# A change to a kernel

A Trainium2 kernel in raw Bass. Each change is traced through the code before it is run; then its result is given, and at the end why.

## The inputs

From the reference program:

~~~python
D_MODEL = 2048
BATCH = 1
SEQ = 512
DEPTH = 1
CTX_LEN = 256
GRID_W = 64
MIX_WIDTH = D_MODEL
A_WIDTH = MIX_WIDTH // 2
A_HEADS = 8
A_HEAD_DIM = A_WIDTH // A_HEADS
A_CHUNK = 128
B_WIDTH = MIX_WIDTH - A_WIDTH
B_HEADS = 8
B_HEAD_DIM = B_WIDTH // B_HEADS
HALF_B = B_HEADS // 2
B_CHUNK = 64
D_FF = 4 * D_MODEL
IN_COLS = 2 * A_WIDTH + 5 * B_WIDTH
EPS = 1e-6
kernel_name = "hybrid_gmlp_hgrn2_dit_layer"
_drawn_inputs = setup_inputs
def setup_inputs(seed: int = 0) -> dict:
    key = jax.random.key(seed)
    ks = jax.random.split(key, 19)
    nrm = jax.random.normal
    d = D_MODEL
    return {
        "x": nrm(ks[0], (BATCH, SEQ, d), jnp.float32),
        "c": nrm(ks[1], (BATCH, d), jnp.float32),
        "ctx": nrm(ks[2], (BATCH, CTX_LEN, d), jnp.float32),
        "c_ctx": nrm(ks[3], (d,), jnp.float32),
        "w_ada": nrm(ks[4], (DEPTH, d, 6 * d), jnp.float32) * d ** -0.5,
        "b_ada": 0.02 * nrm(ks[5], (DEPTH, 6 * d), jnp.float32),
        "norm1_gain": 1.0 + 0.05 * nrm(ks[6], (DEPTH, d), jnp.float32),
        "w_in": nrm(ks[7], (DEPTH, d, IN_COLS), jnp.float32) * d ** -0.5,
        "gmlp_w_s": nrm(ks[8], (DEPTH, A_HEADS, A_CHUNK, A_CHUNK), jnp.float32) * A_CHUNK ** -0.5,
        "gmlp_b_s": 1.0 + 0.05 * nrm(ks[9], (DEPTH, A_HEADS, A_CHUNK), jnp.float32),
        "gmlp_v_gain": 1.0 + 0.05 * nrm(ks[10], (DEPTH, A_HEADS, A_HEAD_DIM), jnp.float32),
        "hgrn_lb_logits": 0.1 * nrm(ks[11], (DEPTH + 1, 2, B_WIDTH), jnp.float32),
        "hgrn_o_gain": 1.0 + 0.05 * nrm(ks[12], (DEPTH, B_HEADS, B_HEAD_DIM), jnp.float32),
        "w_out": nrm(ks[13], (DEPTH, MIX_WIDTH, d), jnp.float32) * MIX_WIDTH ** -0.5,
        "norm2_gain": 1.0 + 0.05 * nrm(ks[14], (DEPTH, d), jnp.float32),
        "w_ff1": nrm(ks[15], (DEPTH, d, D_FF), jnp.float32) * d ** -0.5,
        "w_ff2": nrm(ks[16], (DEPTH, D_FF, d), jnp.float32) * D_FF ** -0.5,
        "final_gain": 1.0 + 0.05 * nrm(ks[17], (d,), jnp.float32),
    }
def setup_inputs(seed=0):
    import zlib
    import numpy as np
    out = dict(_drawn_inputs(seed))
    spreads = {}
    factors = {'ctx': 4.505,
     'c_ctx': 4.182,
     'gmlp_b_s': 3.442,
     'gmlp_v_gain': 3.547,
     'hgrn_lb_logits': 3.096,
     'hgrn_o_gain': 4.019}
    for name, (base, spread) in spreads.items():
        noise = np.random.default_rng([zlib.crc32(name.encode()), seed]).standard_normal(out[name].shape)
        drawn = base * np.exp(spread * noise) if base else spread * noise
        out[name] = __import__('jax').numpy.asarray(drawn.astype(out[name].dtype))
    for name, factor in factors.items():
        out[name] = (out[name] * factor).astype(out[name].dtype)
    return out
~~~

## The kernel

This version passes the check below. Parts that the changes do not touch are left out, as marked.

~~~python
from contextlib import ExitStack
import concourse.bass as bass
from concourse import mybir
F32 = mybir.dt.float32
F32R = mybir.dt.float32r
U8 = mybir.dt.uint8
ACT = mybir.ActivationFunctionType
ALU = mybir.AluOpType
AX = mybir.AxisListType
P = 128
D = 2048
KT = D // P
SEQ, CTX = 512, 256
TT, CT = SEQ // P, CTX // P
HEADS = 8
ROWS, GRID_W = 8, 64
DFF = 8192
BLOCKS = 8
HT = DFF // BLOCKS // P
UNIT = 1024
LEVELS = 7
EPS = 1e-6
KB = 1024
U_CTX_V = 0
U_CTX_HEADS = U_CTX_V + 16
U_V = U_CTX_HEADS + 4 * HEADS
U_HEADS = U_V + 16
U_GU = U_HEADS + 8 * HEADS
U_GV = U_GU + 16
U_OUT = U_GV + 16
U_MLP = U_OUT + 32
UNITS = U_MLP + 32 * BLOCKS
ADA_CHUNKS = 16
STEP_SLOTS = {0: [0, 1], 1: [2], 3: [3], 4: [4], 5: [5], 7: [6], 8: [7], 9: [8], 11: [9], 12: [10], 15: [11]}
def build(nc, ctx_x, x, w_stream, w_ada, cols, small, masks, bs_row, final_row, ws_t, out):
    with ExitStack() as stack:
# ... lines 37 to 39 left out
        def fixed(name, shape, dt=F32):
            n = 1 if dt == U8 else 4
            for s in shape[1:]:
                n *= s
            t = nc.alloc_sbuf_tensor_at(name, shape, dt, offset=where[0])
            where[0] += n + (-n) % 32
            return t
# ... lines 47 to 64 left out
        stat = fixed("stat", [P, 64])
        w0 = where[0]
        assert w0 + 108 * KB <= top, (w0, top)
        def work(name, kb, shape, dt=F32):
            return nc.alloc_sbuf_tensor_at(name, shape, dt, offset=w0 + int(kb * KB))
        C_COL = col[:, 0:32].rearrange("p (k c) -> p k c", c=2)
# ... lines 71 to 73 left out
        VG_COL, OG_COL = col[:, 160:168], col[:, 168:176]
# ... lines 75 to 87 left out
        c_decay = work("c_decay", 94, [P, 2, CTX])
        c_kd = work("c_kd", 96, [P, 2, CTX])
        c_ktok = work("c_ktok", 98, [P, 4, P])
        mask_f32 = work("mask_f32", 100, [P, LEVELS, P])
        s_ctx = work("s_ctx", 100, [P, HEADS, 2, P])
        v_lat = work("v_lat", 0, [P, TT, 1024])
        v_cols = work("v_cols", 16, [P, 2, SEQ])
        mix = work("mix", 16, [P, KT, SEQ])
        q_sb = work("q_sb", 48, [P, SEQ])
        sig = work("sig", 50, [P, 2, SEQ])
        g_sb = work("g_sb", 54, [P, SEQ])
        tot = work("tot", 56, [P, 2, 1024])
        xx = work("xx", 64, [P, 2, SEQ])
        yy = work("yy", 68, [P, 2, SEQ])
        ksum = work("ksum", 72, [P, SEQ])
        score = work("score", 74, [P, TT, P])
        ktok = work("ktok", 76, [P, 6, P])
        state = work("state", 79, [P, 2, 3, P])
        o_norm = work("o_norm", 82, [P, TT, P])
        ada_w = work("ada_w", 85, [P, 2, 2, 512])
        ada_acc = work("ada_acc", 93, [P, 512])
        o_sq = work("o_sq", 95, [P, TT, P])
        gv = work("gv", 0, [P, 2, TT, 512])
        g1_row = work("g1_row", 48, [P, D])
        g2_row = work("g2_row", 56, [P, D])
        g_tmp = work("g_tmp", 64, [P, 2, 512])
        x_res = work("x_res", 68, [P, TT, D])
        ws = work("ws", 100, [P, HEADS, P])
        bs = work("bs", 104, [P, HEADS, P])
        ada_w2 = work("ada_w2", 56, [P, 2, 2, 512])
        ada_acc2 = work("ada_acc2", 8, [P, 512])
        relu_sb = work("relu_sb", 0, [P, 2, SEQ])
        hid_sb = work("hid_sb", 4, [P, 2, SEQ])
        fin_row = work("fin_row", 8, [P, D])
# ... lines 122 to 125 left out
        bank = [stack.enter_context(nc.psum_tensor(f"bank{i}", [P, 512], F32)) for i in range(8)]
        def sem(name):
            return stack.enter_context(nc.semaphore(name))
# ... lines 129 to 135 left out
        lb_step, lb_exp, lb_ready = sem("lb_step"), sem("lb_exp"), sem("lb_ready")
        mask_ready = sem("mask_ready")
        sumsq, root, rstd, normed = sem("sumsq"), sem("root"), sem("rstd"), sem("normed")
        turned, prep_hi, prep_h, prep_lo = sem("turned"), sem("prep_hi"), sem("prep_h"), sem("prep_lo")
        cv_read = sem("cv_read")
        c_scan = sem("c_scan")
        cgate_read, c_step, c_kd_ready = sem("cgate_read"), sem("c_step"), sem("c_kd_ready")
        c_turned, c_ktok_ready, c_state_done, s_ctx_ready = sem("c_turned"), sem("c_ktok_ready"), sem("c_state_done"), sem("s_ctx_ready")
        vt_made, v_turned = sem("vt_made"), sem("v_turned")
        v_read, proj_read = sem("v_read"), sem("proj_read")
        gate_step, scan_ready = sem("gate_step"), sem("scan_ready")
        scores_done, scores_merged, level_ready, tot_ready = sem("scores_done"), sem("scores_merged"), sem("level_ready"), sem("tot_ready")
        k_turned, ktok_ready, kv_done, states_ready = sem("k_turned"), sem("ktok_ready"), sem("kv_done"), sem("states_ready")
        o_done, o_root, o_rstd, o_ready, o_turned, head_out = sem("o_done"), sem("o_root"), sem("o_rstd"), sem("o_ready"), sem("o_turned"), sem("head_out")
        ada_landed = [sem(f"ada_landed{i}") for i in range(2)]
        ada_summed, ada_colsum, mod2_made, mod2_step = sem("ada_summed"), sem("ada_colsum"), sem("mod2_made"), sem("mod2_step")
        row_done, row_read = sem("row_done"), sem("row_read")
        u_read, gv_read = sem("u_read"), sem("gv_read")
        gv_step, gv_root, gv_ready, ws_landed = sem("gv_step"), sem("gv_root"), sem("gv_ready"), sem("ws_landed")
        gv_rstd, mixed_head = sem("gv_rstd"), sem("mixed_head")
        mixed_step, mix_a_ready = sem("mixed_step"), sem("mix_a_ready")
        split_hi, split_lo, x_res_landed = sem("split_hi"), sem("split_lo"), sem("x_res_landed")
        out_done, out_tmp, x_res_ready = sem("out_done"), sem("out_tmp"), sem("x_res_ready")
        relu_made, hid_made, hid_hi_made, hid_ready = sem("relu_made"), sem("hid_made"), sem("hid_hi_made"), sem("hid_ready")
        ff2_done, ff2_tmp, ff2_added = sem("ff2_done"), sem("ff2_tmp"), sem("ff2_added")
# ... lines 161 to 163 left out
        def _(sp):
            for t in range(CT):
                sp.dma_start(ctx_tok[:, t], ctx_x[t * P:(t + 1) * P, :]).then_inc(ctx_landed, 16)
            def load_ada1(i, s, first):
                if not first:
                    sp.wait_ge(ada1_used, 4 * (i - 1) + s + 1)
                sp.dma_start(ada1_w[:, s], w_ada[bass.ds((4 * i + s) * P, P), 0:4096]).then_inc(ada1_landed[s], 16)
            for s in range(4):
                load_ada1(0, s, True)
            with sp.Fori(1, KT // 4) as i:
                for s in range(4):
                    load_ada1(i, s, False)
            def load_unit(q, r, first=False):
                if not first:
                    sp.wait_ge(lo_done, 4 * (q - 1) + r + 1)
                sp.dma_start(raw[:, r], w_stream[bass.ds(4 * q + r, 1)].rearrange("a p n -> (a p) n")).then_inc(raw_landed[r], 16)
            def load_ada2(n, m, dst=ada_w):
                if not (isinstance(n, int) and n == 0 and m < 2):
                    sp.wait_ge(ada_summed, 16 * n + 2 * m - 2)
                src = w_ada[2 * m * P:(2 * m + 2) * P, bass.ds(4096 + 512 * n, 512)]
                sp.dma_start(dst[:, m % 2], src.rearrange("(t p) c -> p t c", p=P)).then_inc(ada_landed[m % 2], 16)
            for r in range(4):
                load_unit(0, r, True)
# ... lines 187 to 233 left out
        def _(pool):
            with pool.Fori(0, UNITS // 4) as q:
                for r in range(4):
                    pool.wait_ge(hi_done, 4 * q + r + 1)
                    pool.tensor_tensor(w_lo[:, r % 2], raw[:, r], w_hi[:, r % 2].bitcast(F32), ALU.subtract).then_inc(lo_done, 1)
        @block.scalar
        def _(act):
            for dst, src in ((col[:], cols), (lbl[:].rearrange("p a b -> p (a b)"), small), (ident[:], masks[0]), ):
                act.dma_start(dst, src).then_inc(small_landed, 16)
            act.dma_start(mask_f32[:], masks[1]).then_inc(small_landed, 16)
            act.wait_ge(small_landed, 64)
            act.activation(cs[:], C_COL, ACT.Silu).then_inc(cs_ready, 1)
            act.wait_ge(lb_step, 2)
            act.activation(lbt[:, 1:3], lbt[:, 1:3], ACT.Exp).then_inc(lb_exp, 1)
            def hi_unit(q, r, static=False):
                if not (static and q == 0 and r < 2):
                    act.wait_ge(unit_used, 4 * q + r - 1)
                act.wait_ge(raw_landed[r], 16 * q + 16)
                act.activation(w_hi[:, r % 2], raw[:, r], ACT.Copy).then_inc(hi_done, 1)
            def hi_next(u0, q, j):
                hi_unit(q + (u0 // 4 + (j + 2) // 4), (j + 2) % 4)
            def roots(n0, count, width, wait_for=True):
                for t in range(count):
                    act.wait_ge(sumsq, n0 + t + 1)
                act.activation(stat[:, n0:n0 + count], stat[:, n0:n0 + count], ACT.Sqrt, bias=stat[:, 63:64], scale=1.0 / width).then_inc(root, 1)
            def prep(n0, count, ntok, hi, s, b):
                for i in range(count):
                    n = n0 + i
                    kt = n % KT
                    act.wait_ge(turned, n + 1)
                    act.activation(hi[:, kt], bank[4 + n % 4][:, 0:ntok], ACT.Identity, bias=b(kt), scale=s(kt)).then_inc(prep_hi, 1)
            act.wait_ge(ones_ready, 2)
            act.wait_ge(ctx_landed, 16 * CT)
            for t in range(CT):
                if t:
                    act.wait_ge(sumsq, t)
                act.activation(x_tok[:, 0], ctx_tok[:, t], ACT.Square, accum_out=stat[:, t:t + 1]).then_inc(sumsq, 1)
            roots(0, CT, D)
            hi_unit(0, 0, True)
# ... lines 273 to 277 left out
            def prep_ctx(n0, count):
                prep(n0, count, CTX, c_hi, lambda k: mod1[:, 1, k, 1:2], lambda k: mod1[:, 0, k, 1:2])
            prep_ctx(0, 6)
            for j in range(16):
# ... lines 282 to 284 left out
                if j in (2, 3, 4, 5):
                    t = j - 2
                    act.wait_ge(x_landed, 16 * TT)
                    if t:
                        act.wait_ge(sumsq, CT + t)
                    act.activation(junk[:], x_tok[:, t], ACT.Square, accum_out=stat[:, 2 + t:3 + t]).then_inc(sumsq, 1)
                if j == 5:
                    roots(2, TT, D)
# ... lines 293 to 299 left out
            def c_ktok_out(h):
                act.wait_ge(c_turned, h + 1)
                act.activation(c_ktok[:], bank[6][:].rearrange("p (a b) -> p a b", b=P), ACT.Copy).then_inc(c_ktok_ready, 1)
            def c_head_act(h, first):
                for j in range(4):
                    hi_next(U_CTX_HEADS, h, j)
                    if j % 2 == 1:
                        d = j // 2
                        act.wait_ge(unit_used, 4 * h + (U_CTX_HEADS + j + 1))
                        if not first:
                            act.wait_ge(c_step, 4 * h)
                        act.activation(c_sig[:, d], bank[d][:, 0:CTX], ACT.Sigmoid).then_inc(cgate_read, 1)
                    if j == 1 and not first:
                        c_ktok_out(h - 1)
# ... lines 314 to 316 left out
            def v_out(i):
                act.wait_ge(v_turned, i + 1)
                act.activation(v_lat[:, :, (4 + i) * P:(5 + i) * P], bank[(0, 1, 2, 4)[i]][:].rearrange("p (c v) -> p c v", v=P), ACT.Copy).then_inc(v_read, 1)
# ... lines 320 to 332 left out
                    act.activation(v_cols[:, i % 2].rearrange("p (c r) -> p c r", r=ROWS), bank[4 + i][:].rearrange("p (r c) -> p c r", c=GRID_W),
                                   ACT.Copy).then_inc(vt_made, 1)
                if j in (12, 14):
                    v_out((j - 12) // 2)
            def scan_act(h, part):
                if part == 0:
                    act.wait_ge(k_turned, h + 1)
                    for d in range(2):
                        act.activation(ktok[:, 3 * d:3 * d + 3], bank[7 - d][:, 0:384].rearrange("p (a b) -> p a b", b=P), ACT.Copy).then_inc(ktok_ready, 1)
                if part == 1:
                    act.wait_ge(o_done, h + 1)
                    for c in range(TT):
                        act.activation(o_sq[:, c], bank[6][:, c * P:(c + 1) * P], ACT.Square, accum_out=stat[:, 16 + c:17 + c]).then_inc(o_root, 1)
                    act.wait_ge(o_root, 5 * h + TT)
                    act.activation(stat[:, 16:20], stat[:, 16:20], ACT.Sqrt, bias=stat[:, 63:64], scale=1.0 / P).then_inc(o_root, 1)
            def permuted(ap, scanned):
                return ap.rearrange("p (r c) -> p c r", c=GRID_W) if scanned else ap
            def straight(ap, scanned):
                return ap.rearrange("p (c r) -> p c r", r=ROWS) if scanned else ap
            def head_act(h, u0, scanned, first, scan_of):
                for j in range(8):
                    hi_next(u0, 2 * h, j)
                    if first and j in (0, 2):
                        v_out(2 + j // 2)
                    if scan_of is not None and j == 4:
# ... lines 358 to 360 left out
                    if j == 1:
                        act.wait_ge(unit_used, 8 * h + (u0 + j + 1))
                        if not first:
                            act.wait_ge(scores_done, 8 * (h - 1) + 1)
                        act.activation(straight(q_sb[:], scanned), permuted(bank[0][:], scanned), ACT.Copy).then_inc(proj_read, 1)
                    if j in (3, 5):
                        d = j // 2 - 1
# ... lines 368 to 389 left out
            def gate_row_out(g, row):
                for c in range(4):
                    act.wait_ge(row_done, 4 * g + c + 1)
                    act.activation(row[:, c * 512:(c + 1) * 512], bank[4 + c][:], ACT.Copy).then_inc(row_read, 1)
            def gv_roots(c):
                act.wait_ge(gv_step, 8 * (c + 1))
                act.activation(stat[:, 20:36], stat[:, 20:36], ACT.Sqrt, bias=stat[:, 63:64], scale=1.0 / P).then_inc(gv_root, 1)
            for j in range(16):
                hi_next(U_GV, 0, j)
# ... lines 399 to 407 left out
            def split(i):
                kt = (i + 8) % KT
                if i == 8:
                    act.wait_ge(mix_a_ready, 4)
                if i == 12:
                    act.wait_ge(mix_a_ready, 8)
                act.activation(h_hi[:, kt], mix[:, kt], ACT.Copy).then_inc(split_hi, 1)
# ... lines 415 to 424 left out
            for t in range(TT):
                act.wait_ge(x_res_ready, 12 + t + 1)
                act.activation(x_norm[:, t], x_res[:, t], ACT.Square, accum_out=stat[:, 6 + t:7 + t]).then_inc(sumsq, 1)
            roots(6, TT, D)
            act.wait_ge(mod2_step, 2)
            prep(2 * KT, KT, SEQ, h_hi, lambda k: mod2[:, 2, k:k + 1], lambda k: mod2[:, 1, k:k + 1])
            act.wait_ge(prep_lo, 3 * KT)
            def hid_act(b, t):
                act.wait_ge(unit_used, 32 * b + (U_MLP + 2 * t + 2))
                if not (isinstance(b, int) and b == 0 and t < 2):
                    act.wait_ge(hid_made, HT * b + t - 1)
                act.activation(relu_sb[:, t % 2], bank[t % 4][:], ACT.Relu).then_inc(relu_made, 1)
                act.wait_ge(hid_made, HT * b + t + 1)
                act.activation(hid_hi[:, t], hid_sb[:, t % 2], ACT.Copy).then_inc(hid_hi_made, 1)
            def mlp_act(b):
                for j in range(32):
                    hi_next(U_MLP, 8 * b, j)
                    if isinstance(b, int) and b == 0 and j == 8:
                        gate_row_out(1, g2_row)
                    if j < 16 and j % 2 == 1:
                        hid_act(b, j // 2)
# ... lines 446 to 453 left out
            for t in range(TT):
                act.wait_ge(ff2_added, 16 * (BLOCKS - 1) + 12 + t + 1)
                act.activation(junk[:], x_res[:, t], ACT.Square, accum_out=stat[:, 10 + t:11 + t]).then_inc(sumsq, 1)
                act.wait_ge(sumsq, 10 + t + 1)
                act.activation(stat[:, 10 + t:11 + t], stat[:, 10 + t:11 + t], ACT.Sqrt, bias=stat[:, 63:64], scale=1.0 / D).then_inc(root, 1)
        @block.vector
        def _(dve):
# ... lines 461 to 476 left out
            dve.tensor_scalar(oml[:], lb[:], -1.0, 1.0, ALU.mult, ALU.add).then_inc(lb_ready, 1)
            def norm_rows(n_root, n0, count, dst, src, n_normed):
                dve.wait_ge(root, n_root)
                dve.reciprocal(stat[:, n0:n0 + count], stat[:, n0:n0 + count]).then_inc(rstd, 1)
                dve.wait_ge(rstd, n_root)
                for t in range(count):
                    dve.tensor_scalar(dst[:, t], src[:, t], stat[:, n0 + t:n0 + t + 1], None, ALU.mult).then_inc(normed, 1)
            def prep(n0, count, ntok, tmp, hi, lo, s, b):
                for i in range(count):
                    n = n0 + i
                    kt = n % KT
                    dve.wait_ge(prep_hi, n + 1)
                    if n >= 2:
                        dve.wait_ge(prep_lo, n - 1)
                    dve.tensor_scalar(tmp[:, n % 2, 0:ntok], bank[4 + n % 4][:, 0:ntok], s(kt), b(kt), ALU.mult, ALU.add).then_inc(prep_h, 1)
                    dve.wait_ge(prep_h, n + 1)
                    dve.tensor_tensor(lo[:, kt], tmp[:, n % 2, 0:ntok], hi[:, kt].bitcast(F32), ALU.subtract).then_inc(prep_lo, 1)
# ... lines 494 to 500 left out
            dve.wait_ge(mod1_ready, 1)
            dve.tensor_scalar(mod1[:, 1], mod1[:, 1], 1.0, None, ALU.add).then_inc(mod1_step, 1)
            dve.wait_ge(mod1_step, 1)
            dve.tensor_tensor(mod1[:, 1], mod1[:, 1], N1_COL.unsqueeze(2).to_broadcast([P, KT, 2]), ALU.mult).then_inc(mod1_step, 1)
# ... lines 505 to 509 left out
            def c_head_dve(h, first):
                for d in range(2):
                    dve.wait_ge(cgate_read, 2 * h + d + 1)
                    if not first:
                        dve.wait_ge(c_kd_ready, 2 * h)
                    dve.tensor_scalar(c_f[:, d], c_sig[:, d], oml[:, d, bass.ds(h, 1)], lb[:, d, bass.ds(h, 1)], ALU.mult, ALU.add).then_inc(c_step, 1)
                    dve.wait_ge(c_step, 4 * h + 2 * d + 1)
                    dve.tensor_scalar(c_k[:, d], c_f[:, d], -1.0, 1.0, ALU.mult, ALU.add).then_inc(c_step, 1)
# ... lines 518 to 526 left out
            def c_state_out(h):
                dve.wait_ge(c_state_done, h + 1)
                dve.tensor_copy(s_ctx[:, bass.ds(h, 1)].rearrange("p a d v -> p (a d v)"), bank[7][:, 0:256]).then_inc(s_ctx_ready, 1)
            dve.wait_ge(ones_ready, 3)
            dve.wait_ge(mask_ready, 1)
# ... lines 532 to 537 left out
            def ada2_part(n, m, w=ada_w, acc=ada_acc):
                dve.wait_ge(ada_landed[m % 2], 64 * n + 16 * (m // 2) + 16)
                for t in range(2):
                    i = 2 * m + t
                    c = cs[:, i, 0:1]
                    if i == 0:
                        dve.tensor_scalar(acc[:], w[:, 0, 0], c, None, ALU.mult).then_inc(ada_summed, 1)
                    else:
                        dve.wait_ge(ada_summed, 16 * n + i)
                        dve.scalar_tensor_tensor(acc[:], w[:, m % 2, t], c, acc[:], ALU.mult, ALU.add).then_inc(ada_summed, 1)
            mod2_flat = mod2[:].rearrange("p g k -> p (g k)")
            def ada2_take(n, b=7):
                dve.wait_ge(ada_colsum, n + 1)
                dve.tensor_tensor(mod2_flat[:, bass.ds(4 * n, 4)], bank[b][:, 508:512], B2_COL[:, bass.ds(4 * n, 4)], ALU.add).then_inc(mod2_made, 1)
            dve.wait_ge(c_kd_ready, 2 * HEADS)
            for n in range(3):
# ... lines 554 to 560 left out
            def totals(lv):
                return tot[:, :, off[lv]:off[lv + 1]]
            def gates(h):
                dve.wait_ge(proj_read, 4 * h + 3)
                for d in range(2):
                    dve.tensor_scalar(tot[:, d, 0:SEQ], sig[:, d], oml[:, d, bass.ds(h, 1)], lb[:, d, bass.ds(h, 1)], ALU.mult, ALU.add).then_inc(gate_step, 1)
                dve.wait_ge(gate_step, 6 * h + 2)
                k = (yy[:, 0], xx[:, 1])
                q = (xx[:, 0], yy[:, 1])
                for d in range(2):
                    dve.tensor_scalar(k[d], tot[:, d, 0:SEQ], -1.0, 1.0, ALU.mult, ALU.add).then_inc(gate_step, 1)
                for d in range(2):
                    dve.tensor_tensor(q[d], q_sb[:], tot[:, d, 0:SEQ], ALU.mult).then_inc(gate_step, 1)
                dve.wait_ge(gate_step, 6 * h + 6)
                dve.tensor_tensor(ksum[:], k[0], k[1], ALU.add).then_inc(scan_ready, 1)
            def merge(h, i):
                b = bank[4 + i % 2][:].rearrange("p (c t) -> p c t", t=P)
                if i == 0:
                    dve.wait_ge(scores_done, 8 * h + 1)
                    dve.tensor_copy(score[:], b).then_inc(scores_merged, 1)
                else:
                    dve.copy_predicated(score[:], mask[:, i - 1].unsqueeze(1).to_broadcast([P, TT, P]), b).then_inc(scores_merged, 1)
            def grow(h, i):
                L = 1 << (i - 1)
                dve.wait_ge(scores_done, 8 * h + i + 1)
                dve.wait_ge(scores_merged, 8 * h + i)
                if i > 1:
                    dve.wait_ge(level_ready, 7 * h + i - 1)
                    dve.wait_ge(tot_ready, 7 * h + i - 1)
                else:
                    dve.wait_ge(scan_ready, h + 1)
                t = totals(i - 1).rearrange("p d (b two) -> p d b two", two=2)
                dve.tensor_tensor(totals(i), t[:, :, :, 0], t[:, :, :, 1], ALU.mult).then_inc(tot_ready, 1)
                for a, half in ((xx, 1), (yy, 0)):
                    a = a[:].rearrange("p d (b two l) -> p d b two l", two=2, l=L)
                    f = t[:, :, :, 1 - half]
                    if L == 1:
                        ins = dve.tensor_tensor(a[:, :, :, half, 0], a[:, :, :, half, 0], f, ALU.mult)
                    else:
                        ins = dve.tensor_tensor(a[:, :, :, half], a[:, :, :, half], f.unsqueeze(3).to_broadcast([P, 2, SEQ // (2 * L), L]), ALU.mult)
                ins.then_inc(level_ready, 1)
            def states(h):
                dve.wait_ge(kv_done, h + 1)
                dve.wait_ge(tot_ready, 7 * h + 7)
                for i in range(3):
                    for d in range(2):
                        c = i if d == 0 else 3 - i
                        before = s_ctx[:, bass.ds(h, 1), d].rearrange("p a v -> p (a v)") if i == 0 else state[:, d, i - 1]
                        if i:
                            dve.wait_ge(states_ready, 6 * h + 2 * (i - 1) + d + 1)
                        slot = c if d == 0 else c - 1
                        dve.scalar_tensor_tensor(state[:, d, i], before, tot[:, d, off[7] + c:off[7] + c + 1],
                                                 bank[7 - d][:, slot * P:(slot + 1) * P], ALU.mult, ALU.add).then_inc(states_ready, 1)
            def o_rows(h):
                dve.wait_ge(o_root, 5 * h + 5)
                dve.reciprocal(stat[:, 16:20], stat[:, 16:20]).then_inc(o_rstd, 1)
                dve.wait_ge(o_rstd, h + 1)
                dve.tensor_tensor(o_norm[:], bank[6][:].rearrange("p (c v) -> p c v", v=P),
                                  stat[:, 16:20].unsqueeze(2).to_broadcast([P, TT, P]), ALU.mult).then_inc(o_ready, 1)
            def head_result(h, scanned):
                dve.wait_ge(o_turned, h + 1)
                dve.wait_ge(proj_read, 4 * h + 4)
                dst = mix[:, bass.ds(h + 8, 1)].rearrange("p a t -> p (a t)")
                src, g = bank[7][:], g_sb[:]
                if scanned:
                    dst, g = (a.rearrange("p (r c) -> p c r", c=GRID_W) for a in (dst, g))
                    src = src.rearrange("p (c r) -> p c r", r=ROWS)
                dve.scalar_tensor_tensor(dst, src, OG_COL[:, bass.ds(h, 1)], g, ALU.mult, ALU.mult).then_inc(head_out, 1)
            def scan_dve(h, scanned, n, then_gates):
                merge(h, 0)
                m = 0
                for i in range(1, LEVELS + 1):
                    grow(h, i)
                    merge(h, i)
                    if i == 2:
                        ada2_take(n - 1)
                    for _ in range((0, 0, 2, 2, 1, 1, 1, 1)[i]):
                        ada2_part(n, m)
                        m += 1
                states(h)
                o_rows(h)
                if then_gates is not None:
                    gates(then_gates)
                head_result(h, scanned)
            gates(0)
            with dve.Fori(1, 5) as h:
                scan_dve(h - 1, False, h + 2, h)
            with dve.Fori(5, HEADS) as h:
                scan_dve(h - 1, True, h + 2, h)
            scan_dve(HEADS - 1, True, 10, None)
            ada2_take(10)
            for m in range(8):
                ada2_part(11, m)
            ada2_take(11)
            dve.wait_ge(mod2_made, 12)
            dve.tensor_scalar(mod2[:, 2], mod2[:, 2], 1.0, None, ALU.add).then_inc(mod2_step, 1)
            dve.wait_ge(mod2_step, 1)
            dve.tensor_tensor(mod2[:, 2], mod2[:, 2], N2_COL, ALU.mult).then_inc(mod2_step, 1)
            rs = stat[:, 20:36].rearrange("p (t h) -> p t h", h=4)
            def gv_squares(c):
                for t in range(TT):
                    n = 8 * c + 2 * t
                    dve.wait_ge(gv_read, 4 * c + t + 1)
                    if n:
                        dve.wait_ge(gv_step, n)
                    dve.tensor_tensor(g_tmp[:, t % 2], gv[:, c, t], gv[:, c, t], ALU.mult).then_inc(gv_step, 1)
                    dve.wait_ge(gv_step, n + 1)
                    dve.tensor_reduce(rs[:, t], g_tmp[:, t % 2].rearrange("p (h d) -> p h d", d=P), AX.X, ALU.add).then_inc(gv_step, 1)
            def gv_norm(c):
                dve.wait_ge(gv_root, c + 1)
                dve.reciprocal(stat[:, 20:36], stat[:, 20:36]).then_inc(gv_rstd, 1)
                dve.wait_ge(gv_rstd, c + 1)
                for t in range(TT):
                    v = gv[:, c, t].rearrange("p (h d) -> p h d", d=P)
                    dve.tensor_tensor(v, v, rs[:, t].unsqueeze(2).to_broadcast([P, 4, P]), ALU.mult).then_inc(gv_ready, 1)
            def mixing(c):
                for i in range(4):
                    h = 4 * c + i
                    dve.wait_ge(mixed_head, h + 1)
                    if i == 0:
                        dve.wait_ge(gv_ready, 4 * c + 4)
                    if h >= 2:
                        dve.wait_ge(mix_a_ready, h - 1)
                    dve.scalar_tensor_tensor(g_tmp[:, i % 2].rearrange("p (n t) -> p n t", t=P), bank[4 * c + i][:].rearrange("p (n t) -> p n t", t=P),
                                             VG_COL[:, h:h + 1], bs[:, h].unsqueeze(1).to_broadcast([P, TT, P]), ALU.mult, ALU.add).then_inc(mixed_step, 1)
                    dve.wait_ge(mixed_step, h + 1)
                    dve.tensor_tensor(mix[:, h], mix[:, h], g_tmp[:, i % 2], ALU.mult).then_inc(mix_a_ready, 1)
# ... lines 688 to 693 left out
            def split(i):
                kt = (i + 8) % KT
                dve.wait_ge(split_hi, i + 1)
                dve.tensor_tensor(h_lo[:, kt], mix[:, kt], h_hi[:, kt].bitcast(F32), ALU.subtract).then_inc(split_lo, 1)
# ... lines 698 to 707 left out
            def first_residual(c):
                for t in range(TT):
                    n = 4 * c + t
                    dve.wait_ge(out_done, 3 * c + t + 1) if t < 3 else dve.wait_ge(unit_used, U_OUT + 8 * (c + 1))
                    if n >= 2:
                        dve.wait_ge(x_res_ready, n - 1)
                    dve.tensor_tensor(g_tmp[:, n % 2], bank[4 * (c % 2) + t][:], g1_row[:, c * 512:(c + 1) * 512], ALU.mult).then_inc(out_tmp, 1)
                    dve.wait_ge(out_tmp, n + 1)
                    dve.tensor_tensor(x_res[:, t, c * 512:(c + 1) * 512], x_res[:, t, c * 512:(c + 1) * 512], g_tmp[:, n % 2], ALU.add).then_inc(x_res_ready, 1)
            def ada2_late(n, m0, m1):
                for m in range(m0, m1):
                    ada2_part(n, m, ada_w2, ada_acc2)
# ... lines 720 to 737 left out
            def hid(b, t):
                dve.wait_ge(relu_made, HT * b + t + 1)
                if not (isinstance(b, int) and b == 0 and t < 2):
                    dve.wait_ge(hid_ready, HT * b + t - 1)
                dve.tensor_tensor(hid_sb[:, t % 2], relu_sb[:, t % 2], relu_sb[:, t % 2], ALU.mult).then_inc(hid_made, 1)
                dve.wait_ge(hid_hi_made, HT * b + t + 1)
                dve.tensor_tensor(hid_lo[:, t], hid_sb[:, t % 2], hid_hi[:, t].bitcast(F32), ALU.subtract).then_inc(hid_ready, 1)
            def second_residual(b, c, t):
                n = 4 * c + t
                dve.wait_ge(ff2_done, 12 * b + (3 * c + t + 1)) if t < 3 else dve.wait_ge(unit_used, 32 * b + (U_MLP + 16 + 4 * (c + 1)))
                if not (isinstance(b, int) and b == 0 and n < 2):
                    dve.wait_ge(ff2_added, 16 * b + n - 1)
                dve.tensor_tensor(g_tmp[:, n % 2], bank[4 * (1 - c % 2) + t][:], g2_row[:, c * 512:(c + 1) * 512], ALU.mult).then_inc(ff2_tmp, 1)
                dve.wait_ge(ff2_tmp, 16 * b + n + 1)
                dve.tensor_tensor(x_res[:, t, c * 512:(c + 1) * 512], x_res[:, t, c * 512:(c + 1) * 512], g_tmp[:, n % 2], ALU.add).then_inc(ff2_added, 1)
            def mlp_dve(b):
                for t in range(HT):
                    hid(b, t)
                if isinstance(b, int) and b == 0:
                    dve.wait_ge(row_read, 8)
                for c in range(4):
                    for t in range(TT):
                        second_residual(b, c, t)
# ... lines 761 to 770 left out
        def _(pe):
# ... lines 772 to 781 left out
            def prep(n0, count, src, ntile, n_normed):
                for i in range(count):
                    n = n0 + i
                    kt = n % KT
                    if n % KT == 0:
                        pe.wait_ge(normed, n_normed)
                    if n >= 4:
                        pe.wait_ge(prep_h, n - 3)
                    for t in range(ntile):
                        mm = pe.transpose(bank[4 + n % 4][:, t * P:(t + 1) * P], src[:, t, kt * P:(kt + 1) * P], ident[:])
                    mm.then_inc(turned, 1)
            pe.wait_ge(mod1_ready, 1)
            prep(0, 6, ctx_tok, CT, CT)
            def tall(r, half, dst, hi, lo, between=(None, None)):
                for k in range(8):
                    if k % 4 == 0 and between[k // 4] is not None:
                        between[k // 4]()
                    kt = 8 * half + k
                    wh, wl = w_hi[:, r % 2, k * P:(k + 1) * P], w_lo[:, r % 2, k * P:(k + 1) * P]
                    pe.matmul(dst, wh, hi[:, kt], start=(kt == 0), stop=False)
                    pe.matmul(dst, wh, lo[:, kt], start=False, stop=False)
                    mm = pe.matmul(dst, wl, hi[:, kt], start=False, stop=(kt == KT - 1))
                return mm
            def wide(r, kts, first, last, banks, hi, lo, tokens, wait_tile=None):
                mms = []
                for k in range(2):
                    if wait_tile is not None:
                        wait_tile(k)
                    for t, b in enumerate(banks):
# ... lines 811 to 818 left out
            def raster(a, kt, t):
                return a[:, kt, t * P:(t + 1) * P]
# ... lines 821 to 831 left out
            def c_turn(h):
                pe.wait_ge(c_kd_ready, 2 * h + 2)
                for d in range(2):
                    for t in range(CT):
                        mm = pe.transpose(bank[6][:, (2 * d + t) * P:(2 * d + t + 1) * P], c_kd[:, d, t * P:(t + 1) * P], ident[:])
                mm.then_inc(c_turned, 1)
            def c_states(h):
                pe.wait_ge(c_ktok_ready, h + 1)
                for d in range(2):
                    for t in range(CT):
                        mm = pe.matmul(bank[7][:, d * P:(d + 1) * P], c_ktok[:, 2 * d + t], v_ctx[:, t, bass.ds(P * h, P)], start=(t == 0), stop=(t == CT - 1))
                mm.then_inc(c_state_done, 1)
            def c_head_pe(h, first):
                for j in range(4):
                    pe.wait_ge(lo_done, 4 * h + (U_CTX_HEADS + j + 1))
                    d = j // 2
                    if j % 2 == 0 and not first:
                        pe.wait_ge(cgate_read, 2 * h - 1 + d)
                    if j == 1 and not first:
                        c_turn(h - 1)
                    if j == 3 and not first:
                        c_states(h - 1)
                    tall(j, j % 2, bank[d][:, 0:CTX], c_hi, c_lo).then_inc(unit_used, 1)
# ... lines 855 to 859 left out
            def ada2_colsum(n, b=7, acc=ada_acc):
                pe.wait_ge(ada_summed, 16 * n + 16)
                for i in range(4):
                    mm = pe.matmul(bank[b][:, 508 + i:509 + i], acc[:, i * P:(i + 1) * P], ones[:, 0:1], start=True, stop=True)
                mm.then_inc(ada_colsum, 1)
            V_BANK = (0, 1, 2, 4)
            def v_turn_pe(i):
                pe.wait_ge(vt_made, i + 1)
                pe.wait_ge(v_read, 4)
                for c in range(TT):
                    mm = pe.transpose(bank[V_BANK[i]][:, c * P:(c + 1) * P], v_cols[:, i % 2, c * P:(c + 1) * P], ident[:])
                mm.then_inc(v_turned, 1)
# ... lines 872 to 880 left out
                else:
                    mm = tall(j % 4, j % 2, bank[4 + i // 2][:], h_hi, h_lo)
                mm.then_inc(unit_used, 1)
                if j in (11, 13, 15):
                    v_turn_pe((j - 11) // 2)
                if j == 1:
                    c_turn(HEADS - 1)
                if j == 3:
                    c_states(HEADS - 1)
                if j == 9:
                    pe.wait_ge(v_read, 4)
                    ada2_colsum(0, 3)
            def half_of(a, i, chunk, second):
                v = a[:, chunk * P:(chunk + 1) * P].rearrange("p (b two l) -> p b two l", two=2, l=1 << (i - 1))
                v = v[:, :, 1 if second else 0]
                return v[:, :, 0] if i == 1 else (v[:, 0] if i == LEVELS else v)
            def step(h, i):
                if i <= LEVELS:
                    b = bank[4 + i % 2]
                    if i == 0:
                        pe.wait_ge(scan_ready, h + 1)
                    if i >= 2:
                        pe.wait_ge(level_ready, 7 * h + i - 1)
                        pe.wait_ge(scores_merged, 8 * h + i - 1)
                    for c in range(TT):
                        whole = slice(c * P, (c + 1) * P)
                        if i == 0:
                            mm = pe.matmul(b[:, whole], ksum[:, whole], q_sb[:, whole], start=True, stop=True)
                        else:
                            pe.matmul(half_of(b, i, c, True), yy[:, 0, whole], half_of(xx[:, 0], i, c, True), start=True, stop=True)
                            mm = pe.matmul(half_of(b, i, c, False), xx[:, 1, whole], half_of(yy[:, 1], i, c, False), start=True, stop=True)
                    mm.then_inc(scores_done, 1)
                elif i == 8:
                    pe.wait_ge(mod2_made, h + 3)
                    pe.wait_ge(level_ready, 7 * h + 7)
                    for c in range(3):
                        pe.transpose(bank[7][:, c * P:(c + 1) * P], yy[:, 0, c * P:(c + 1) * P], ident[:])
                        mm = pe.transpose(bank[6][:, c * P:(c + 1) * P], xx[:, 1, (c + 1) * P:(c + 2) * P], ident[:])
                    mm.then_inc(k_turned, 1)
                elif i == 9:
                    pe.wait_ge(ktok_ready, 2 * h + 2)
                    for c in range(3):
                        pe.matmul(bank[7][:, c * P:(c + 1) * P], ktok[:, c], v_lat[:, c, bass.ds(P * h, P)], start=True, stop=True)
                        mm = pe.matmul(bank[6][:, c * P:(c + 1) * P], ktok[:, 3 + c], v_lat[:, c + 1, bass.ds(P * h, P)], start=True, stop=True)
                    mm.then_inc(kv_done, 1)
                elif i == 10:
                    pe.wait_ge(states_ready, 6 * h + 6)
                    pe.wait_ge(scores_merged, 8 * h + 8)
                    for c in range(TT):
                        whole = slice(c * P, (c + 1) * P)
                        ctx_state = lambda d: s_ctx[:, bass.ds(h, 1), d].rearrange("p a v -> p (a v)")
                        sf = ctx_state(0) if c == 0 else state[:, 0, c - 1]
                        sb = ctx_state(1) if c == 3 else state[:, 1, 2 - c]
                        pe.matmul(bank[6][:, whole], score[:, c], v_lat[:, c, bass.ds(P * h, P)], start=True, stop=False)
                        pe.matmul(bank[6][:, whole], xx[:, 0, whole], sf, start=False, stop=False)
                        mm = pe.matmul(bank[6][:, whole], yy[:, 1, whole], sb, start=False, stop=True)
                    mm.then_inc(o_done, 1)
                else:
                    pe.wait_ge(o_ready, h + 1)
                    for c in range(TT):
                        mm = pe.transpose(bank[7][:, c * P:(c + 1) * P], o_norm[:, c], ident[:])
                    mm.then_inc(o_turned, 1)
            def steps(h, slot):
                if h is None or slot not in STEP_SLOTS:
                    return None
                def run():
                    for i in STEP_SLOTS[slot]:
                        step(h, i)
                return run
# ... lines 950 to 988 left out
            def gate_row(g):
                for c in range(4):
                    for i in range(4):
                        k = 4 * c + i
                        src = mod2[:, 3 * g, k:k + 1].to_broadcast([P, P])
                        mm = pe.matmul(bank[4 + c][:, i * P:(i + 1) * P], src, ident[:], start=True, stop=True)
                    mm.then_inc(row_done, 1)
            def mix_heads(c):
                pe.wait_ge(ws_landed, 32)
                pe.wait_ge(gv_ready, 4 * c + 4)
                for i in range(4):
                    for n in range(TT):
                        mm = pe.matmul(bank[4 * c + i][:, n * P:(n + 1) * P], gv[:, c, n, i * P:(i + 1) * P], ws[:, 4 * c + i], start=True, stop=True)
                    mm.then_inc(mixed_head, 1)
# ... lines 1003 to 1093 left out
def tall_units(w):
    n = w.shape[1] // P
    return w.reshape(2, 8, P, n, P).transpose(3, 0, 2, 1, 4).reshape(2 * n, P, UNIT)
def wide_units(w):
    k, n = w.shape[0] // (2 * P), w.shape[1] // 512
    return w.reshape(k, 2, P, n, 512).transpose(3, 0, 2, 1, 4).reshape(n * k, P, UNIT)
def kernel(**inputs):
# ... lines 1101 to 1105 left out
    U, V, Q, I, FF, FB, G = (w_in[:, 1024 * i:1024 * (i + 1)] for i in range(7))
    def tile(w, h):
        return w[:, h * P:(h + 1) * P]
# ... lines 1109 to 1120 left out
    def columns(v):
        return v.reshape(-1, P).T
# ... lines 1123 to 1136 left out
    ap = {k[3:]: nc.dram_tensor(k, v.shape, mybir.dt.from_np(v.dtype), kind="ExternalInput").ap() for k, v in arrays.items()}
    out = nc.dram_tensor("out", (SEQ, D), F32, kind="ExternalOutput").ap()
# ... lines 1139 to 1142 left out
~~~

## The check

Each version is built for the chip and then run in the instruction-level simulator with its race detector on. The run must end, and the outputs must be finite and agree with the reference within bounds. A version can fail by a data race, a semaphore race, a deadlock, NaN or inf, wrong values, a read of memory that it has not written, or a refusal by the build. The simulator fills memory that was never written with NaN and refuses most reads of bytes that still belong to an earlier tile.

## Change 1, to the kernel above

~~~diff
--- before.py
+++ after.py
@@ -97,8 +97,11 @@
         sig = work("sig", 50, [P, 2, SEQ])
         g_sb = work("g_sb", 54, [P, SEQ])
         tot = work("tot", 56, [P, 2, 1024])
-        xx = work("xx", 64, [P, 2, SEQ])
-        yy = work("yy", 68, [P, 2, SEQ])
+        kq = work("kq", 64, [P, 4, SEQ])
+        yy = kq[:, 0:2]
+        xx = kq[:, 2:4]
+        k_meet = work("k_meet", 97, [P, SEQ])
+        q_meet = work("q_meet", 95, [P, SEQ])
         ksum = work("ksum", 72, [P, SEQ])
         score = work("score", 74, [P, TT, P])
         ktok = work("ktok", 76, [P, 6, P])
@@ -145,6 +148,7 @@
         v_read, proj_read = sem("v_read"), sem("proj_read")
         gate_step, scan_ready = sem("gate_step"), sem("scan_ready")
         scores_done, scores_merged, level_ready, tot_ready = sem("scores_done"), sem("scores_merged"), sem("level_ready"), sem("tot_ready")
+        decayed = sem("decayed")
         k_turned, ktok_ready, kv_done, states_ready = sem("k_turned"), sem("ktok_ready"), sem("kv_done"), sem("states_ready")
         o_done, o_root, o_rstd, o_ready, o_turned, head_out = sem("o_done"), sem("o_root"), sem("o_rstd"), sem("o_ready"), sem("o_turned"), sem("head_out")
         ada_landed = [sem(f"ada_landed{i}") for i in range(2)]
@@ -573,6 +577,17 @@
                     dve.tensor_tensor(q[d], q_sb[:], tot[:, d, 0:SEQ], ALU.mult).then_inc(gate_step, 1)
                 dve.wait_ge(gate_step, 6 * h + 6)
                 dve.tensor_tensor(ksum[:], k[0], k[1], ALU.add).then_inc(scan_ready, 1)
+                meet(1)
+            def meet(L):
+                for dst, first, step in ((k_meet, 0, 3), (q_meet, 1, 1)):
+                    dims = [[4 * SEQ, P], [2 * L, SEQ // (2 * L)], [step * SEQ + L, 2]] + ([[1, L]] if L > 1 else [])
+                    src = bass.AP(kq, first * SEQ, dims)
+                    if L == 1:
+                        dst = dst[:].rearrange("p (b two) -> p b two", two=2)
+                    else:
+                        dst = dst[:].rearrange("p (b two l) -> p b two l", two=2, l=L)
+                    ins = dve.tensor_copy(dst, src)
+                ins.then_inc(level_ready, 1)
             def merge(h, i):
                 b = bank[4 + i % 2][:].rearrange("p (c t) -> p c t", t=P)
                 if i == 0:
@@ -582,23 +597,28 @@
                     dve.copy_predicated(score[:], mask[:, i - 1].unsqueeze(1).to_broadcast([P, TT, P]), b).then_inc(scores_merged, 1)
             def grow(h, i):
                 L = 1 << (i - 1)
-                dve.wait_ge(scores_done, 8 * h + i + 1)
-                dve.wait_ge(scores_merged, 8 * h + i)
+                dve.wait_ge(level_ready, 7 * h + i)
                 if i > 1:
-                    dve.wait_ge(level_ready, 7 * h + i - 1)
                     dve.wait_ge(tot_ready, 7 * h + i - 1)
-                else:
-                    dve.wait_ge(scan_ready, h + 1)
+                    dve.wait_ge(decayed, 7 * h + i - 1)
+                if i == LEVELS:
+                    dve.wait_ge(scores_done, 8 * h + i + 1)
+                    dve.wait_ge(scores_merged, 8 * h + i)
                 t = totals(i - 1).rearrange("p d (b two) -> p d b two", two=2)
                 dve.tensor_tensor(totals(i), t[:, :, :, 0], t[:, :, :, 1], ALU.mult).then_inc(tot_ready, 1)
                 for a, half in ((xx, 1), (yy, 0)):
-                    a = a[:].rearrange("p d (b two l) -> p d b two l", two=2, l=L)
+                    a = a.rearrange("p d (b two l) -> p d b two l", two=2, l=L)
                     f = t[:, :, :, 1 - half]
                     if L == 1:
                         ins = dve.tensor_tensor(a[:, :, :, half, 0], a[:, :, :, half, 0], f, ALU.mult)
                     else:
                         ins = dve.tensor_tensor(a[:, :, :, half], a[:, :, :, half], f.unsqueeze(3).to_broadcast([P, 2, SEQ // (2 * L), L]), ALU.mult)
-                ins.then_inc(level_ready, 1)
+                ins.then_inc(decayed, 1)
+                if i < LEVELS:
+                    dve.wait_ge(scores_done, 8 * h + i + 1)
+                    dve.wait_ge(scores_merged, 8 * h + i)
+                    dve.wait_ge(decayed, 7 * h + i)
+                    meet(2 * L)
             def states(h):
                 dve.wait_ge(kv_done, h + 1)
                 dve.wait_ge(tot_ready, 7 * h + 7)
@@ -632,15 +652,16 @@
                 for i in range(1, LEVELS + 1):
                     grow(h, i)
                     merge(h, i)
-                    if i == 2:
+                    if i == 3:
                         ada2_take(n - 1)
-                    for _ in range((0, 0, 2, 2, 1, 1, 1, 1)[i]):
+                    for _ in range((0, 0, 0, 1, 2, 2, 2, 1)[i]):
                         ada2_part(n, m)
                         m += 1
                 states(h)
+                if then_gates is not None:
+                    dve.wait_ge(o_done, h + 1)
+                    gates(then_gates)
                 o_rows(h)
-                if then_gates is not None:
-                    gates(then_gates)
                 head_result(h, scanned)
             gates(0)
             with dve.Fori(1, 5) as h:
@@ -890,29 +911,23 @@
                 if j == 9:
                     pe.wait_ge(v_read, 4)
                     ada2_colsum(0, 3)
-            def half_of(a, i, chunk, second):
-                v = a[:, chunk * P:(chunk + 1) * P].rearrange("p (b two l) -> p b two l", two=2, l=1 << (i - 1))
-                v = v[:, :, 1 if second else 0]
-                return v[:, :, 0] if i == 1 else (v[:, 0] if i == LEVELS else v)
             def step(h, i):
                 if i <= LEVELS:
                     b = bank[4 + i % 2]
                     if i == 0:
                         pe.wait_ge(scan_ready, h + 1)
                     if i >= 2:
-                        pe.wait_ge(level_ready, 7 * h + i - 1)
                         pe.wait_ge(scores_merged, 8 * h + i - 1)
+                    if i >= 1:
+                        pe.wait_ge(level_ready, 7 * h + i)
+                    k, q = (ksum, q_sb) if i == 0 else (k_meet, q_meet)
                     for c in range(TT):
                         whole = slice(c * P, (c + 1) * P)
-                        if i == 0:
-                            mm = pe.matmul(b[:, whole], ksum[:, whole], q_sb[:, whole], start=True, stop=True)
-                        else:
-                            pe.matmul(half_of(b, i, c, True), yy[:, 0, whole], half_of(xx[:, 0], i, c, True), start=True, stop=True)
-                            mm = pe.matmul(half_of(b, i, c, False), xx[:, 1, whole], half_of(yy[:, 1], i, c, False), start=True, stop=True)
+                        mm = pe.matmul(b[:, whole], k[:, whole], q[:, whole], start=True, stop=True)
                     mm.then_inc(scores_done, 1)
                 elif i == 8:
                     pe.wait_ge(mod2_made, h + 3)
-                    pe.wait_ge(level_ready, 7 * h + 7)
+                    pe.wait_ge(decayed, 7 * h + 7)
                     for c in range(3):
                         pe.transpose(bank[7][:, c * P:(c + 1) * P], yy[:, 0, c * P:(c + 1) * P], ident[:])
                         mm = pe.transpose(bank[6][:, c * P:(c + 1) * P], xx[:, 1, (c + 1) * P:(c + 2) * P], ident[:])
~~~

### Trace

1. Hunks, in order.
 - Layout: `xx` and `yy` become slices of `kq` (64 to 72 KB). New are `k_meet` at 97 and `q_meet` at 95.
 - Semaphore `decayed` is added.
 - `gates` gains `meet(1)`. `meet(L)` makes two copies out of `kq`, then one `level_ready` increment.
 - `grow` takes new waits, increments `decayed`, and ends in `meet(2 * L)` for i < 7.
 - `scan_dve`: `ada2_take` moves to i == 3 and the `ada2_part` counts change. `gates(then_gates)` moves ahead of `o_rows`, behind a wait on `o_done`.
 - PE `step`: `half_of` is gone. Steps 1 to 7 use one matmul per chunk from `k_meet` and `q_meet`. Step 8 waits on `decayed`.

2. The slices. In `kq`, `yy[:, 0]` is slot 0 (forward key), `yy[:, 1]` slot 1 (backward query), `xx[:, 0]` slot 2 (forward query), `xx[:, 1]` slot 3 (backward key). The size is 4 * 512 * 4 = 8192 bytes, 64 to 72 KB, ending where `ksum` starts. `gates` still writes `k = (yy[:, 0], xx[:, 1])` and `q = (xx[:, 0], yy[:, 1])`, so the bytes have a writer under the new names.

3. Does `meet` select what the two old matmuls did? Formerly, second-half queries took `xx[:, 0]` with keys `yy[:, 0]`, and first-half queries took `yy[:, 1]` with keys `xx[:, 1]`. In `meet`, k_meet has first = 0, step 3: first half from slot 0, second half from slot 3 at offset L. q_meet has first = 1, step 1: first half from slot 1, second half from slot 2.
 A cross pair therefore meets forward key with forward query, or backward with backward. Pairs within one half differ from before, and the level mask in `copy_predicated` has to exclude them. The mask rows are built in left-out lines; a level's mask that took same-half pairs would make different levels overlap, so the cross-pair meaning is the one consistent with the old code.

4. Bounds and legality of the AP. The partition step is 4 * SEQ = 2048 elements, exactly one row of `kq`, as the Trainium skill's SBUF page demands of dim 0. For L = 64 the last element is 3 * 128 + (1536 + 64) + 63 = 2047, the last of the row. For L = 1 it is 255 * 2 + 1537 = 2047. For q_meet the last is 512 + 384 + 576 + 63 = 1535. There are at most four dims, and the copies stay in SBUF. In bounds.

5. `level_ready` counts. Head 0: `meet(1)` gives 1, and `grow` i = 1..6 give 2..7. Step i waits for 7h + i, so step 1 waits 1, step 4 waits 4 and step 7 waits 7. Head 7 starts at 49 and ends at 56.
 `decayed` goes up seven times a head. `grow(h, 2)` waits 7h + 1, and step 8 waits 7h + 7. These match.

6. Can `meet` overwrite operands under the PE? In `grow`, `meet(2 * L)` comes after `dve.wait_ge(scores_done, 8 * h + i + 1)`, so step i has finished reading. It also follows `decayed` 7h + i, so its source is written. The next `grow` waits for `level_ready` 7h + i + 1 before it changes `xx` and `yy`, so the copies have read.
 At i = 7 there is no meet, and the score wait keeps `merge(h, 7)` safe. Banks alternate 4 + i % 2. Step i waits for `scores_merged` 8h + i - 1, which is merge i - 2 done in the same bank. Clean.

7. Ada work. (0,0,0,1,2,2,2,1) sums to 8, as before. `ada2_take(n - 1)` still precedes the first `ada2_part(n, 0)`, which rewrites `ada_acc`, so the column sum has read it. Step 8 waits `mod2_made` h + 3, raised at i == 3, before any state work. No cycle appears in this.

8. Gates before `o_rows`: do its overwrites wait for readers? Step 10 of head h reads `xx`, `yy`, `state` and `score` and increments `o_done`. `dve.wait_ge(o_done, h + 1)` covers them. `tot` was read by `states` on the same queue, and step 10 waited for `states_ready` 6h + 6. Step 7 read `k_meet` and `q_meet` earlier on the PE. Bank 6 stays untouched until `o_rows`: next-head steps 0 to 7 use banks 4 and 5. So these sources are covered.

9. Who else owns the bytes of `k_meet` and `q_meet`? `k_meet` is 97 to 99. Its visible neighbours are `c_kd` (96 to 98) and `c_ktok` (98 to 100), whose last readers `c_turn(HEADS - 1)` and `c_states(HEADS - 1)` are PE work ahead of the head projections that `proj_read` 3 follows.
 `q_meet` is 95 to 97. `o_sq = work("o_sq", 95, [P, TT, P])` has 4 * 128 * 4 = 2048 bytes: also exactly 95 to 97. The two share every byte.

10. When is `o_sq` written? ACT's `scan_act(h, 1)` does `act.wait_ge(o_done, h + 1)` and then four activations `act.activation(o_sq[:, c], bank[6]..., ACT.Square, ...).then_inc(o_root, 1)`. Nobody reads `o_sq`; it is the discarded main output, but it is written.
 The DVE meanwhile does `dve.wait_ge(o_done, h + 1)`, `gates(h + 1)` and inside it `meet(1)`, which writes `q_meet`. Both engines are released by the same increment.

11. Does anything later order them? The old order had `o_rows` first, with `dve.wait_ge(o_root, 5 * h + 5)`, which comes after all four squares. The change puts that wait after `gates`. Inside `gates(h + 1)` the waits are `proj_read` 4(h + 1) + 3, `gate_step` and nothing on `o_root`.
 Could `proj_read` imply the squares? Its third increment of a head comes from the gate activation at j == 5, while `o_done` comes from slot 12, which by two slots per unit is the start of unit j = 6. The call of part 1 in `head_act` lies in left-out lines. Its natural place is from j = 6 on, after the third `proj_read`, so that increment does not cover the squares.

12. By numbers for head 0: `o_done` reaches 1. ACT writes `o_sq` chunks 0 to 3, raising `o_root` to 4. The DVE finds `proj_read` at 7 already, runs seven operations and the k_meet copy, then writes all 2048 bytes of `q_meet`, then waits `o_root` 5 in `o_rows`. Only time separates the writes. If ACT were late, squares would replace queries that step 1 of head 1 reads. A race detector that goes by semaphores sees two unordered writes, on every head with a successor (0 to 6).

13. Remaining places: `head_result` still waits `o_turned` and `proj_read` 4h + 4. `q_sb` is overwritten after `scores_done` 8(h - 1) + 1, which follows `gates`' reads through `scan_ready`. No other fault shows.

14. Forecast: arithmetic, counts and AP hold. The first fault is the alias of `q_meet` with `o_sq`, left unordered once `gates` goes ahead of the `o_root` wait: ACT and DVE writes to the same SBUF bytes. The residual doubt is the left-out place of scan part 1. A data race is expected.

Verdict before the run: it fails with a data race (chance of passing: 6 in 100).

### Result

The version failed with a data race.

~~~text
RaceCondition: Single-core race (core 0)
WRITE(o_sq_100) without proper synchronization with prior op WRITE(q_meet_92) which is DVE instruction #294, but this WRITE is only synchronized with DVE instructions through #285.
Prior Instruction I-3119 : DVE TensorCopy out=[dt.float32@q_meet_92_set:[[512, 128], [1, 512]]] in=[dt.float32@kq_90_set+512:[[2048, 128], [2, 256], [513, 2]]]  update:S[level_ready]++1
Current Instruction I-1345 : ACT Activation wait:S[o_done]>=R[Activation_Activation___fori_1256_i_snap_1259] out=[dt.float32@o_sq_100_set:[[512, 128], [1, 128]], dt.float32@stat_66_set+16:[[64, 128], [1, 1]]] in=[dt.float32@bank6_set:[[512, 128], [1, 128]], 0, 1, 0] func=ActivationFunctionType.Square  update:S[o_root]++1
~~~

## Trying a fix

Steps 9 to 12 found this fault: `q_meet_92` (DVE #294) and `o_sq_100` share 95 to 97 KB. #285 is the last `states` operation; #294 is nine later, at the end of `gates`. The discarded squares need other bytes; `o_norm` offers 82 to 84, already ordered by `o_root`.

~~~diff
--- before.py
+++ after.py
@@ -110,5 +110,5 @@
         ada_w = work("ada_w", 85, [P, 2, 2, 512])
         ada_acc = work("ada_acc", 93, [P, 512])
-        o_sq = work("o_sq", 95, [P, TT, P])
+        o_sq = work("o_sq", 82, [P, TT, P])
         gv = work("gv", 0, [P, 2, TT, 512])
         g1_row = work("g1_row", 48, [P, D])
~~~

The squares leave `q_meet`. On `o_norm`'s bytes they follow the previous head's transposes through `o_done`, and `o_rows` waits for `o_root` 5h + 5 before it writes there. No count changes and no space is added. The risks are an earlier owner of 82 to 84 KB in left-out lines, and a second fault from the earlier `gates` or the moved ada work. Neither shows in the printed code, so a pass is likely. Chance of passing: 87 in 100.

The patched version passed the check.

The run confirms that the placement at 82 frees `q_meet` from the squares, and shows no fault that the first hid; it was not run on a chip. The patch cures the fault: the bytes no longer meet, and `gates` stays ahead of `o_rows`. It gives up no part of the change. Another place to mend is `scan_dve`: a wait for `o_root` 5h + 4 before `gates(then_gates)` would order the writes, but would hold the gates behind the squares; it was not run.

## Why change 1 failed

The deciding rule is that two engines' writes to the same bytes need a semaphore wait between them; it is in the message and in the code's offsets. In the starting kernel `q_meet` did not exist, and `o_rows` waited on `o_root` before `gates`.

The result on a chip could be wrong too: the Trainium skill's page "Trainium Architecture — The Big Picture" says that engines synchronize only through semaphores, and late squares would replace queries that step 1 of the next head reads (not run on a chip).

The trace in hindsight. Step 9's list of owners is incomplete: `x_res` (68 to 100) also covers both new buffers, and `c_decay` (94 to 96) and `c_kd` (96 to 98) each cover half of `q_meet`. Step 9's overlap of `q_meet` with `o_sq` and steps 10 to 12 decided the case and hold; step 12's late-ACT case is the order reported.

Step 3 rested on the left-out mask rows, and step 11 on the left-out call of part 1 in `head_act`. The pass of the patched version, which keeps `meet`, settles in the simulator the mask reading, the access pattern and the semaphore counts. The message settles that `proj_read` does not order the squares.

To carry over. When a change moves an operation ahead of a semaphore wait, or gives it a new fixed-offset buffer, list every buffer at the bytes it touches, discarded activation outputs included, and find what still orders each write there against the other engines' reads and writes.
